# A change to a kernel

A Trainium2 kernel in raw Bass. Each change is traced through the code before it is run; then its result is given, and at the end why.

## The inputs

From the reference program:

~~~python
D_MODEL = 1024
BATCH = 1
SEQ = 256
DEPTH = 2
DEC_BATCH = 8
DEC_SEQ = 8
PAST_LEN = 2048
PAGE_SIZE = 128
GM_WIDTH = 1024
GM_GROUPS = 4
GM_GROUP_DIM = GM_WIDTH // GM_GROUPS
GM_CHUNK = 128
HG_HEADS = 8
HG_DK = 128
HG_DV = 128
HG_WIDTH = HG_HEADS * HG_DK
HG_CHUNK = 64
D_FF = 2816
N_EXPERTS = 8
TOP_K = 2
D_FF_EXPERT = 2816
N_DENSE = (DEPTH + 1) // 2
N_MOE = DEPTH // 2
IN_COLS = 2 * GM_WIDTH + 4 * HG_WIDTH + 2 * D_MODEL
EPS = 1e-6
kernel_name = "hybrid_gmlp_hgrn2_decoder_step"
_drawn_inputs = setup_inputs
def setup_inputs(seed: int = 0) -> dict:
    key = jax.random.key(seed)
    ks = jax.random.split(key, 40)
    nrm = lambda k, shape, s: jax.random.normal(k, shape, jnp.float32) * s
    d = D_MODEL
    return {
        "x_prompt": nrm(ks[0], (BATCH, SEQ, d), 1.0),
        "x_sample": nrm(ks[1], (DEC_BATCH, DEC_SEQ, d), 1.0),
        "c_prompt": nrm(ks[2], (BATCH, d), 1.0),
        "c_sample": nrm(ks[3], (DEC_BATCH, d), 1.0),
        "state_hgrn": nrm(ks[4], (DEPTH, DEC_BATCH, HG_HEADS, HG_DK, HG_DV), 0.5),
        "w_in": nrm(ks[5], (DEPTH, d, IN_COLS), d ** -0.5),
        "gm_ln_w": 1.0 + nrm(ks[6], (DEPTH, GM_WIDTH), 0.02),
        "gm_ln_b": nrm(ks[7], (DEPTH, GM_WIDTH), 0.02),
        "gm_ws": nrm(ks[8], (DEPTH, GM_GROUPS, GM_CHUNK, GM_CHUNK), GM_CHUNK ** -0.5),
        "gm_bs": 1.0 + nrm(ks[9], (DEPTH, GM_GROUPS, GM_CHUNK), 0.02),
        "hg_lb_raw": nrm(ks[10], (DEPTH, HG_WIDTH), 0.5),
        "hg_norm_w": 1.0 + nrm(ks[11], (DEPTH, HG_DV), 0.02),
        "w_branch_a": nrm(ks[12], (DEPTH, GM_WIDTH, d), GM_WIDTH ** -0.5),
        "w_branch_b": nrm(ks[13], (DEPTH, HG_WIDTH, d), HG_WIDTH ** -0.5),
        "w_out": nrm(ks[14], (DEPTH, d, d), d ** -0.5),
        "w_ada": nrm(ks[15], (DEPTH, d, 6 * d), 0.5 * d ** -0.5),
        "b_ada": nrm(ks[16], (DEPTH, 6 * d), 0.02),
        "norm_pre_mix": 1.0 + nrm(ks[17], (DEPTH, d), 0.02),
        "norm_post_mix": 1.0 + nrm(ks[18], (DEPTH, d), 0.02),
        "norm_pre_ffn": 1.0 + nrm(ks[19], (DEPTH, d), 0.02),
        "norm_post_ffn": 1.0 + nrm(ks[20], (DEPTH, d), 0.02),
        "w_ffn_gate": nrm(ks[21], (N_DENSE, d, D_FF), d ** -0.5),
        "w_ffn_up": nrm(ks[22], (N_DENSE, d, D_FF), d ** -0.5),
        "w_ffn_down": nrm(ks[23], (N_DENSE, D_FF, d), D_FF ** -0.5),
        "w_router": nrm(ks[24], (N_MOE, d, N_EXPERTS), d ** -0.5),
        "b_router": nrm(ks[25], (N_MOE, N_EXPERTS), 0.01),
        "w_exp_gate": nrm(ks[26], (N_MOE, N_EXPERTS, d, D_FF_EXPERT), d ** -0.5),
        "w_exp_up": nrm(ks[27], (N_MOE, N_EXPERTS, d, D_FF_EXPERT), d ** -0.5),
        "w_exp_down": nrm(ks[28], (N_MOE, N_EXPERTS, D_FF_EXPERT, d), D_FF_EXPERT ** -0.5),
    }
def setup_inputs(seed=0):
    import zlib
    import numpy as np
    out = dict(_drawn_inputs(seed))
    spreads = {}
    factors = {'gm_ln_w': 7.736,
     'gm_ln_b': 8.885,
     'gm_bs': 10.394,
     'hg_norm_w': 3.793,
     'norm_post_mix': 2.731,
     'norm_post_ffn': 3.095,
     'b_router': 2.852}
    for name, (base, spread) in spreads.items():
        noise = np.random.default_rng([zlib.crc32(name.encode()), seed]).standard_normal(out[name].shape)
        drawn = base * np.exp(spread * noise) if base else spread * noise
        out[name] = __import__('jax').numpy.asarray(drawn.astype(out[name].dtype))
    for name, factor in factors.items():
        out[name] = (out[name] * factor).astype(out[name].dtype)
    return out
~~~

## The kernel

This version passes the check below. Parts that the changes do not touch are left out, as marked.

~~~python
from contextlib import ExitStack
import numpy as np
import concourse.bass as bass
from concourse import mybir
F32 = mybir.dt.float32
F32R = mybir.dt.float32r
I32 = mybir.dt.int32
U8 = mybir.dt.uint8
U32 = mybir.dt.uint32
ALU = mybir.AluOpType
ACT = mybir.ActivationFunctionType
AX = mybir.AxisListType
P = 128
D = 1024
KD = D // P
TP = 256
NS, LS = 8, 8
TS = NS * LS
T = TP + TS
SEQS = 1 + NS
TT = 3
# ... lines 22 to 24 left out
KF = FF // P
NE = 8
# ... lines 27 to 31 left out
EXTRA = 4
JOBS = NE + EXTRA
GROUPS = [(0, 512), (1024, 512), (2048, 384)]
GPAIRS = KD * len(GROUPS)
PAIRS = GPAIRS + KF // 2
HI_RING, RAW_RING = 5, 7
TQ = T // 4
AHEAD = 2
def side_units():
# ... lines 41 to 48 left out
    for p in range(PAIRS):
        plan[p] = [(number + i, what, k) for i, (what, k) in enumerate(units[p])]
        number += len(units[p])
    return plan, number
SIDE, JAUX = side_units()
assert JAUX % 2 == 0
FILLS = {28: 0, 30: 1}
HM_TILES = (2, 0, 1)
HM_BANKS = ((4, 5, 6), (2, 1, 4))
TABLE_PAIRS = {17: 0, 20: 1, 22: 2, 25: 3, 28: 4}
# ... lines 59 to 64 stand in the diff
TURNED = {tile_at(k)[0]: s for units in SIDE.values() for s, what, k in units if what == "turn"}
PARTS = ["f", "q", "v", "i", "u", "g", "A", "ga", "gb", "B", "O"]
COL = {"u": 0, "v": 1024, "q": 2048, "f": 3072, "i": 4096, "g": 5120, "ga": 6144, "gb": 7168}
RIDES = {("ga", 0): [(0, "o", 0), (9, "norm", 0)],
         ("ga", 1): [(0, "o", 1), (4, "within", 0), (9, "norm", 1)],
         ("ga", 2): [(0, "o", 2), (4, "read", 0), (9, "norm", 2), (10, "step", 0), (12, "step", 1)],
         ("ga", 3): [(0, "o", 3), (4, "read", 1), (9, "norm", 3), (10, "step", 2), (12, "step", 3)],
         ("gb", 0): [(0, "read", 2), (4, "step", 4), (6, "step", 5), (8, "read", 3), (12, "step", 6), (14, "step", 7)],
         ("gb", 1): [(0, "read", 4), (4, "step", 8), (6, "step", 9), (8, "read", 5), (12, "step", 10), (14, "step", 11)],
         ("gb", 2): [(0, "read", 6), (4, "read", 7), (8, "spread", 0), (9, "spread", 1), (10, "step", 12), (12, "step", 13),
                     (14, "spread", 2), (15, "spread", 3)],
         ("gb", 3): [(1, "norm", 4), (6, "step", 14), (10, "step", 15)]}
# ... lines 77 to 86 left out
SH1, SC1, G1, SH2, SC2, G2 = range(6)
# ... lines 88 to 147 left out
class Seen:
    def __init__(self, eng):
        self.eng, self.n = eng, {}
    def next(self, sem):
        self.n[id(sem)] = self.n.get(id(sem), 0) + 1
        self.eng.wait_ge(sem, self.n[id(sem)])
# ... lines 154 to 157 left out
    def step(self, ins, sem):
        ins.then_inc(sem, 1)
        self.next(sem)
def build(nc, a, out):
    ctx = ExitStack()
    with ctx:
        sems = {}
        def sem(name):
            if name not in sems:
                sems[name] = ctx.enter_context(nc.semaphore(name))
            return sems[name]
        low = (nc.sbuf_base + 31) // 32 * 32
        def at(name, shape, dt, offset):
            return nc.alloc_sbuf_tensor_at(name, shape, dt, offset=low + offset, align_bytes=16)
        RING = 0
        O_X = 73728
        O_H1 = O_X + 10240
# ... lines 175 to 179 left out
        O_I = O_K + 10240
        O_V = O_I + 12288
        O_A = O_V + 12288
# ... lines 183 to 194 left out
        X = at("x", [P, KD, T], F32, O_X)
# ... lines 196 to 223 left out
        SA = at("sa", [P, KD, T], F32, O_A)
# ... lines 225 to 229 left out
        XTM = at("xtm", [P, TT, D], F32, O_I)
# ... lines 231 to 240 left out
        O_R = RING + 8 * D * RAW_RING
# ... lines 242 to 247 left out
        SG = at("sg", [P, 2, 512], F32, O_R + 2560)
        YEL = at("yel", [P, D], F32R, O_R + 6656)
        YEH = at("yeh", [P, D], F32R, O_R + 10752)
        PTS = at("pts", [P, T], F32R, O_R + 14848)
# ... lines 252 to 257 stand in the diff
        S1 = at("s1", [P, TT, NE], F32, R0 + 320)
        S2 = at("s2", [P, TT, NE], F32, R0 + 416)
        SEL = at("sel", [P, TT, NE], F32, R0 + 512)
        WT = at("wt", [P, TT, NE], F32, R0 + 608)
        PR = at("pr", [P, TT, 4], F32, R0 + 704)
        POS = at("pos", [P, TT, NE], F32, R0 + 768)
        CNT = at("cnt", [P, 8, NE], F32, R0 + 864)
        POSJ = at("posj", [P, TT, JOBS + 1], F32, R0 + 1184)
        WJ = at("wj", [P, TT, JOBS + 1], F32, R0 + 1376)
        OH = at("oh", [P, 3, EXTRA, NE], F32, O_H1 + 16384)
        JT = at("jt", [P, EXTRA, TT, NE], F32, O_H1 + 16768)
        PRE = at("pre", [P, 3, 16], F32, O_H1 + 17152)
        JR = at("jr", [P, EXTRA, TT], F32, O_H1 + 17344)
        XI = at("xi", [1, 8], I32, R0 + 1824)
        XF = at("xf", [P, 8], F32, R0 + 1856)
        o = O_M
        CF = at("cf", [P, C_N], F32, o)
        CSF = at("csf", [P, KD, SEQS], F32, o + 7952)
        ROOT1 = at("root1", [P, 1], F32, o + 8288)
        EPST = at("epst", [P, 1], F32, o + 8304)
        MARK = at("mark", [P, 7], F32, o + 8320)
        CM = at("cm", [P, 8, P], U8, o + 2112)
        ONESR = at("ones", [P, P], F32R, o + 3136)
        ONES = ONESR[:, :].bitcast(F32)
        MOD = at("mod", [P, ADA_SLOTS * KD, SEQS], F32, o + 3648)
# ... lines 283 to 288 left out
        AM = at("am", [P, KD, SEQS], F32, o + 12512)
# ... lines 290 to 302 left out
        PS = ctx.enter_context(nc.psum_tensor("ps", [P, 8, 512], F32))
        ident = CF[:, C_ID:C_ID + P]
# ... lines 305 to 319 left out
        sq_made, sq_used, ms_made, std_made = sem("sq_made"), sem("sq_used"), sem("ms_made"), sem("std_made")
        dve_step = sem("dve_step")
        x_ready = sem("x_ready")
# ... lines 323 to 326 left out
        m_aux_in, m_aux_out, p_made, gt_hi = sem("m_aux_in"), sem("m_aux_out"), sem("p_made"), sem("gt_hi")
        m_tile, xe_in, xe_out, y_hi = sem("m_tile"), sem("xe_in"), sem("xe_out"), sem("y_hi")
        xe_hi, idx_made, xg_in, hd_stored = sem("xe_hi"), sem("idx_made"), sem("xg_in"), sem("hd_stored")
# ... lines 330 to 347 left out
        def _(sp):
# ... lines 349 to 352 left out
            def load_unit(n):
# ... lines 354 to 371 left out
                if n >= RAW_UNITS:
                    sp.wait_ge(unit_used, n - RAW_UNITS + 1)
# ... lines 374 to 376 left out
            for n in range(len(UNITS)):
                load_unit(n)
                for s in range(3):
                    first = last[s] + RAW_UNITS - 1
                    if n == first and s != 1:
                        sp.wait_ge(sem("on_made"), s // 2 + 1)
# ... lines 383 to 385 left out
            def load_job(job, e, first=False):
# ... lines 387 to 389 left out
                for n in range(PAIRS):
                    if not (first and n < RAW_RING):
                        sp.wait_ge(m_used, job * PAIRS + (n - RAW_RING + 1))
# ... lines 393 to 401 left out
                    if first and n == RAW_RING - 1:
                        for i, t in enumerate(HM_TILES):
                            rows = P if t < 2 else TS
                            sp.wait_ge(sem("hm0_out"), i + 1)
                            sp.wait_ge(sem("hm1_out"), i + 1)
                            sp.dma_start(HD[1 + P * t:1 + P * t + rows, :], HMF[0:rows, t, :]).then_inc(hd_stored, 16)
            sp.wait_ge(unit_used, len(UNITS))
            sp.wait_ge(psum_out, CHUNKS)
            load_job(0, 0, first=True)
            with sp.Fori(1, NE) as job:
                load_job(job, job)
            sp.wait_ge(sem("routed"), 1)
            extra = sp.value_load(XI[0:1, 4:5], min_val=0, max_val=EXTRA)
            with sp.Fori(0, EXTRA) as k:
# ... lines 416 to 429 stand in the diff
            V = nc.vector
            made_lo = [0]
            def lo_until(n):
# ... lines 433 to 439 left out
            def modulation(g, bank=7):
                see.next(turned)
# ... lines 442 to 453 left out
            def pause_turned(s):
                modulation(PAUSE_GROUPS[s])
# ... lines 456 to 463 left out
            def st(ins):
                see.step(ins, dve_step)
            def v3(t):
                return t[:, 0:KD * T].rearrange("p (k t) -> p k t", k=KD)
            nsq = [0]
            def stats_dve(n, size, tiles, rows=P):
                nsq[0] += tiles
                dve.wait_ge(sq_used, nsq[0])
# ... lines 472 to 474 left out
                see.step(V.reciprocal(RSTD[0:rows, 0:n], RST[0:rows, 0:n]), dve_step if rows == P else sem("heads_rstd"))
            def rstd_dve(bank, lows=None):
                nsq[0] += KD
                see.next(std_made)
                V.reciprocal(RSTD[:, 0:TQ], RST[:, 0:TQ]).then_inc(sem("recip_made"), 1)
                if lows is not None:
                    lo_until(lows)
                see.next(sem("rstd_spread"))
                return PS[:, bank, 0:T]
            def seq(m):
                return m[:, :, 1:SEQS].unsqueeze(3).broadcast_to([P, m.shape[1], NS, LS])
            def samples(t):
                return t[:, :, TP:T].rearrange("p k (s t) -> p k s t", s=NS)
# ... lines 488 to 533 left out
            def gate_dve(l, w, kind):
                g = mod_tile(l, kind)
                dve.wait_ge(ada_made, made_group(l, kind))
                see.step(V.tensor_tensor(AM[:, :, :], MOD[:, g:g + KD, :],
                                         VEC[:, 1, w + 8 * l:w + 8 * l + 8].unsqueeze(2).broadcast_to([P, KD, SEQS]),
                                         ALU.mult), sem("gate_made"))
            def gated(d):
                return see.note(V.tensor_scalar(SA[:, d, 0:TP], SA[:, d, 0:TP], AM[:, d, 0:1], None, ALU.mult), dve_step)
# ... lines 542 to 549 left out
            def post_norm_dve(c=None):
                rb = rstd_dve(4)
                made = []
                for q in range(5):
                    s, p = slice(2 * q, 2 * q + 2), slice(2 * q - 2, 2 * q)
                    if q == 3 and c is not None:
                        dve.wait_ge(psum_out, c + 1)
                        dve.wait_ge(dve_step, gated_samples(3))
                    if q < 4:
                        made.append(see.note(V.tensor_tensor(SA[:, s, :], SA[:, s, :], over_k(rb, 2),
                                                             ALU.mult), dve_step))
                    if q:
                        dve.wait_ge(dve_step, made[q - 1])
                        V.tensor_tensor(X[:, p, :], X[:, p, :], SA[:, p, :], ALU.add).then_inc(x_ready, 2)
                        see.n[id(x_ready)] = see.n.get(id(x_ready), 0) + 2
# ... lines 565 to 936 left out
            def m_lo_part(job, n):
                w = 4 * GROUPS[n % PAIRS // KD][1] if n % PAIRS < GPAIRS else 2 * D
                dve.wait_ge(m_hi, job * PAIRS + (n + 1))
                V.tensor_tensor(MLO[:, n % RAW_RING, 0:w], MRAW[:, n % RAW_RING, 0:w],
                                MHI[:, n % HI_RING, 0:w].bitcast(F32), ALU.subtract).then_inc(m_lo, 1)
# ... lines 942 to 946 left out
            def picked(src):
                see.step(V.tensor_copy(IW[:, :], src), sem("iw_made"))
# ... lines 949 to 953 left out
            for i in range(TT):
                dve.wait_ge(sem("hm_in"), i + 1)
                V.tensor_copy(*hm_unit(i, 0)).then_inc(sem("hm0_out"), 1)
            st(V.memset(LG[:, :, :], 0.0))
            dve.wait_ge(sem("wr_in"), 32)
            see.next(sem("lg_in"))
# ... lines 960 to 974 left out
            see.step(V.memset(SEL[TS:P, 2, :], 0.0), sem("sel_made"))
# ... lines 976 to 980 left out
            see.next(sem("top_exp"))
# ... lines 982 to 987 left out
            see.next(sem("pos_in"))
# ... lines 989 to 994 left out
            V.tensor_copy(WJ[:, :, 0:NE], WT[:, :, :])
            V.memset(POSJ[:, :, JOBS:], -1.0)
            st(V.memset(WJ[:, :, JOBS:], 0.0))
# ... lines 998 to 1012 stand in the diff
                else:
                    st(V.tensor_copy(XF[:, 4:5], CNT[:, 5, NE - 1:NE]))
                    V.tensor_copy(XI[0:1, 0:5], XF[0:1, 0:5]).then_inc(sem("routed"), 1)
                    see.next(sem("routed"))
# ... lines 1017 to 1035 left out
            def extra_slots():
# ... lines 1037 to 1040 left out
                st(V.tensor_reduce(JR[:, :, :], JT[:, :, :, :], AX.X, ALU.add))
                st(V.tensor_scalar(POSJ[:, :, NE:NE + EXTRA].rearrange("p t k -> p k t"), JR[:, :, :], -1.0, None, ALU.add))
            def extra_weights():
                n = [P, EXTRA, TT, NE]
                st(V.tensor_tensor(JT[:, :, :, :], WT[:, :, :].unsqueeze(1).broadcast_to(n),
                                   OH[:, 0].unsqueeze(2).broadcast_to(n), ALU.mult))
                st(V.tensor_reduce(JR[:, :, :], JT[:, :, :, :], AX.X, ALU.add))
                V.tensor_copy(WJ[:, :, NE:NE + EXTRA].rearrange("p t k -> p k t"), JR[:, :, :])
                st(V.tensor_tensor(OH[:, 2], OH[:, 0], CF[:, C_IOTA8:C_IOTA8 + 8].unsqueeze(1).broadcast_to([P, EXTRA, NE]),
# ... lines 1050 to 1055 stand in the diff
                        for i in range(2):
                            dve.wait_ge(gate_out, job * 6 + (2 * (p // KD) + i + 1))
                            if i == 0:
                                dve.wait_ge(m_tile, job * 9 + (3 * (p // KD) + 2))
                            else:
                                dve.wait_ge(m_used, job * PAIRS + (p + 1))
                            V.tensor_tensor(SG[:, i, 0:w], SG[:, i, 0:w],
                                            PS[:, GROUP_BANKS[p // KD][2 * i + 1], 0:w], ALU.mult)\
                                .then_inc(prod_made, 1)
                    if p == PAIRS - 1:
                        for h in range(2):
                            dve.wait_ge(y_hi, job * 2 + (h + 1))
                            ins = V.scalar_tensor_tensor(YEL[:, 512 * h:512 * h + 512], PS[:, DOWN_BANKS[h], :], SW[:, 0:1],
# ... lines 1069 to 1076 stand in the diff
                        dve.wait_ge(y_made, job + 1)
                        V.tensor_copy(SW[:, :], IW[:, 0:1])
                    if p - 1 in FILLS:
                        low_fill(FILLS[p - 1], job * 2 + (2 + FILLS[p - 1]))
                    for s, what, k in SIDE[p]:
                        bank = 4 + s % 2
                        if what == "combine":
                            dve.wait_ge(m_aux_in, job * JAUX + (s + 1))
                            V.tensor_tensor(SA[:, k, :], SA[:, k, :], PS[:, bank, 0:T], ALU.add)\
                                .then_inc(m_aux_out, 1)
                        elif what == "turn":
                            f0, nf = tile_at(k)
                            dve.wait_ge(gt_hi, job * 6 + (k + 1))
                            V.tensor_tensor(GTL[:, f0:f0 + nf, :],
                                            PS[:, bank, 0:nf * P].rearrange("p (k n) -> p k n", k=nf),
                                            GTH[:, f0:f0 + nf, :].bitcast(F32), ALU.subtract)\
                                .then_inc(m_aux_out, 1)
                        elif what == "place":
                            dve.wait_ge(m_aux_in, job * JAUX + (s + 1))
                            V.tensor_copy(PTS[:, :], PS[:, bank, 0:T]).then_inc(m_aux_out, 1)
                        else:
                            dve.wait_ge(m_aux_in, job * JAUX + (s + 1))
                            V.tensor_copy(IW[:, :], PS[:, bank, 0:2]).then_inc(m_aux_out, 1)
                            dve.wait_ge(m_aux_out, job * JAUX + (AHEAD + s + 1))
# ... lines 1101 to 1109 left out
            extra = dve.value_load(XI[0:1, 4:5], min_val=0, max_val=EXTRA)
            with dve.Fori(0, EXTRA) as k:
                with dve.If(k < extra):
                    job_dve(k + NE)
# ... lines 1114 to 1136 stand in the diff
            A = nc.scalar
            made_hi = [0]
            def hi_until(n):
                while made_hi[0] < min(n, len(SPLIT)):
# ... lines 1141 to 1145 left out
                    A.activation(WHI[:, h % HI_UNITS, 0:w], RAW[:, u % RAW_UNITS, 0:w], ACT.Copy).then_inc(hi_made, 1)
                    made_hi[0] += 1
            def rows_done(at_):
                if at_ in ROWS_AT and ROWS_AT[at_][1] == KD - 2:
                    act.wait_ge(unit_used, ROWS_AT[at_][2] + 2)
                    A.activation(ROWS[:, :], PS[:, 7, 0:CW], ACT.Copy).then_inc(rows_out, 1)
# ... lines 1152 to 1154 left out
            nsq = [0]
            def square(src):
                if nsq[0] >= 4:
                    act.wait_ge(sq_used, nsq[0] - 3)
                A.activation(square_slot(nsq[0]), src, ACT.Square).then_inc(sq_made, 1)
                nsq[0] += 1
            def root(n, rows=P):
                see.next(ms_made)
                A.activation(RST[0:rows, 0:n], RST[0:rows, 0:n], ACT.Sqrt).then_inc(std_made, 1)
            def root_quarters():
                act.wait_ge(sq_used, nsq[0])
                A.activation(RST[:, 0:TQ], PS[:, 6, 0:TQ], ACT.Sqrt, bias=EPST[:, 0:1], scale=1.0 / D).then_inc(std_made, 1)
            def out_chunk(c, k):
# ... lines 1168 to 1173 left out
                if k < 3:
                    A.activation(SA[:, 2 * k:2 * k + 2, :], PS[:, 2 * j:2 * j + 2, 0:T], ACT.Copy).then_inc(psum_out, 1)
                else:
                    see.next(sem("gate_made"))
                    root_quarters()
                    for m in range(2):
                        A.activation(SA[:, 2 * k + m, 0:TP], PS[:, 2 * j + m, 0:TP], ACT.Copy,
                                     scale=AM[:, 2 * k + m, 0:1])
# ... lines 1182 to 1184 left out
            def pause_rows(s):
                act.wait_ge(sem("pause_made"), 2 * s + 2)
                A.activation(ROWSP[:, :], PS[:, 7, 0:CW], ACT.Copy).then_inc(rows_out, 1)
            def square_x(number):
                for d in range(KD):
                    if number:
                        act.wait_ge(x_ready, KD * (number - 1) + d + 1)
# ... lines 1192 to 1228 left out
            for i in range(4):
# ... lines 1230 to 1234 left out
                for d in range(2 * i, 2 * i + 2):
                    see.next(sem("xr_made"))
                    A.activation(v3(H1H)[:, d, 0:TP], HT[:, d, 0:TP], ACT.Identity,
                                 bias=MOD[:, mod_tile(0, SH1) + d, 0:1]).then_inc(sem("h_hi"), 1)
            hi_until(HI_UNITS)
            for l in range(DEPTH):
# ... lines 1241 to 1311 left out
                def alone(n):
                    if n >= 3:
                        act.wait_ge(aux_out, mark["st", l, n - 3])
                    A.activation(IM[:, n % 3, :], IT[:, 2, 512 * (n % 2):512 * (n % 2) + 512], ACT.Copy,
                                 scale=CF[:, C_SEQ + n // 2:C_SEQ + n // 2 + 1]).then_inc(sem("im_made"), 1)
# ... lines 1317 to 1334 left out
                for k in range(4):
# ... lines 1336 to 1344 left out
                    if k == 3:
                        act.wait_ge(sem("on_made"), l + 1)
                        act.wait_ge(aux_out, mark["spread", l, 3])
                        for d in range(0, KD, 2):
                            A.activation(v3(H1H)[:, d:d + 2, :], HT[:, d:d + 2, :], ACT.Copy).then_inc(sem("h_hi"), 1)
# ... lines 1350 to 1353 left out
                for k in range(4):
# ... lines 1355 to 1358 left out
                    A.activation(v3(H2H)[:, 2 * k:2 * k + 2, :], SA[:, 2 * k:2 * k + 2, :],
                                 ACT.Copy).then_inc(sem("merged_hi"), 1)
# ... lines 1361 to 1366 left out
                if l == 0:
                    pause_rows(0)
                    states_stored(act, 0)
                    for i in range(11):
                        for j in range(2):
# ... lines 1372 to 1375 left out
                            A.activation(T1[:, j], banks(j), (ACT.Silu, ACT.Copy)[j]).then_inc(psum_out, 1)
                            hi_next(c)
                        act.wait_ge(sem("ffn_prod"), i + 1)
                        A.activation(PRH[:, 2 * i:2 * i + 2, :], T2[:, :, :], ACT.Copy).then_inc(sem("ffn_hi"), 1)
# ... lines 1380 to 1386 left out
            def m_hi_part(job, n):
                w = 4 * GROUPS[n % PAIRS // KD][1] if n % PAIRS < GPAIRS else 2 * D
                act.wait_ge(m_raw[n % RAW_RING], job * (32 * (PAIRS // RAW_RING)) + 32 * (n // RAW_RING + 1))
                if n >= HI_RING:
                    act.wait_ge(m_used, job * PAIRS + (n - HI_RING + 1))
                A.activation(MHI[:, n % HI_RING, 0:w], MRAW[:, n % RAW_RING, 0:w], ACT.Copy).then_inc(m_hi, 1)
            def gathered(k, number):
                act.wait_ge(xe_in, number + 1)
                A.activation(XEH[:, 4 * k:4 * k + 4, :],
                             PS[:, FILL_BANKS[k], :].rearrange("p (k n) -> p k n", k=4), ACT.Copy).then_inc(xe_hi, 1)
            for i in range(TT):
                act.wait_ge(sem("hm_in"), TT + i + 1)
                A.activation(*hm_unit(i, 1), ACT.Copy).then_inc(sem("hm1_out"), 1)
            pause_rows(2)
            see.next(sem("top_made"))
# ... lines 1402 to 1412 stand in the diff
                        w = GROUPS[p // KD][1]
                        for i in range(2):
                            act.wait_ge(m_tile, job * 9 + (3 * (p // KD) + 1 + 2 * i))
                            A.activation(SG[:, i, 0:w], PS[:, GROUP_BANKS[p // KD][2 * i], 0:w],
                                         ACT.Silu).then_inc(gate_out, 1)
                    if p == PAIRS - 1:
                        act.wait_ge(m_used, job * PAIRS + PAIRS)
# ... lines 1420 to 1427 stand in the diff
                            f0, nf = tile_at(k)
                            act.wait_ge(m_aux_in, job * JAUX + (s + 1))
                            A.activation(GTH[:, f0:f0 + nf, :],
                                         PS[:, 4 + s % 2, 0:nf * P].rearrange("p (k n) -> p k n", k=nf), ACT.Copy)\
# ... lines 1432 to 1434 left out
            with act.Fori(0, NE) as job:
                job_act(job)
            act.wait_ge(sem("routed"), 1)
            extra = act.value_load(XI[0:1, 4:5], min_val=0, max_val=EXTRA)
# ... lines 1439 to 1452 stand in the diff
            small = sem("small_in")
            pool.dma_start(CF[:, :], a["const_f"]).then_inc(small, 16)
            vec = sem("vec_in")
            pool.dma_start(VR[0:96, 0, :], a["b_ada"].rearrange("l (j p) -> (l j) p", p=P)).then_inc(vec, 16)
            for n, k in enumerate(("norm_pre_mix", "norm_post_mix", "norm_pre_ffn", "norm_post_ffn", "hg_lb_raw")):
# ... lines 1458 to 1460 left out
            pool.memset(ONES[:, :], 1.0).then_inc(sem("ones_set"), 1)
            see.step(pool.memset(MARK[:, :], 0.0), sem("mark_zero"))
            pool.memset(MARK[:, 3:4], 1.0).then_inc(sem("mark_set"), 1)
            pool.memset(EPST[:, :], EPS).then_inc(sem("eps_set"), 1)
# ... lines 1465 to 1470 left out
            see.next(sem("mask_made"))
            for l in range(DEPTH):
# ... lines 1473 to 1476 left out
                pool.dma_start(LNW[:, :], a["gm_ln_w"][l:l + 1, :].broadcast_to([P, D])).then_inc(sem("ln_in"), 16)
                pool.dma_start(LNB[:, :], a["gm_ln_b"][l:l + 1, :].broadcast_to([P, D])).then_inc(sem("ln_in"), 16)
                pool.dma_start(WSR[:, :, :], a["gm_ws"][l].rearrange("g t s -> t g s")).then_inc(ws_in, 16)
                pool.dma_start(WSRR[:, :, :], a["gm_ws_r"][l].rearrange("g t s -> t g s")).then_inc(ws_in, 16)
                see.next(sem("wsrs_zero"))
# ... lines 1482 to 1484 left out
                if l:
                    pool.wait_ge(x_ready, 2 * KD)
                see.step(pool.memset(BGS[:, :], 0.0), sem("bs_zero"))
                for g in range(G4):
# ... lines 1489 to 1492 left out
                    pool.dma_start(BGS[32 * g:32 * g + 2, TP:T].rearrange("p (s t) -> p s t", s=NS),
                                   row[:, 0:LS].unsqueeze(1).broadcast_to([2, NS, LS])).then_inc(bs_in, 16)
                see.step(pool.memset(IT[TS:P, 2, :], 0.0), sem("it_zero"))
# ... lines 1496 to 1500 left out
                see.next(sem("v_ready"))
                pool.dma_start(out["v"][l].rearrange("s t d -> (s t) d"), VT[0:TS, 2, :]).then_inc(sem("v_stored"), 16)
                pool.wait_ge(sem("level_made"), 8 * l + 2)
                see.step(pool.memset(KTM[TS:P, 2, :], 0.0), sem("ktm_zero"))
# ... lines 1505 to 1517 left out
                pool.dma_start(out["sp"][l, 0].rearrange("h k v -> k h v"), ST[:, 1]).then_inc(sem("sp_stored"), 16)
# ... lines 1519 to 1546 left out
        def _(pe):
# ... lines 1548 to 1555 left out
            def stat(first, last, n=T, src=None):
# ... lines 1557 to 1564 left out
                else:
                    for c in range(4):
                        ins = M.matmul(PS[32 * c:32 * c + 32, 6, 0:TQ], ONES[:, 0:32],
                                       square_slot(counts["sq"] - 1)[:, c * TQ:(c + 1) * TQ], start=first, stop=last,
                                       skip_group_check=True)
                ins.then_inc(sq_used, 1)
            def spread_rstd(bank):
                counts["spread"] += 1
                pe.wait_ge(sem("recip_made"), counts["spread"])
                for c in range(4):
                    ins = M.matmul(PS[:, bank, c * TQ:(c + 1) * TQ],
                                   CF[:, C_ID + 32 * c:C_ID + 32 * c + 1].broadcast_to([P, P]), RSTD[:, 0:TQ],
                                   start=True, stop=True, skip_group_check=True)
                ins.then_inc(sem("rstd_spread"), 1)
# ... lines 1579 to 1586 left out
            def warm(n, bank):
                for _ in range(n):
                    M.matmul(PS[:, bank, 0:T], ONES[:, :], CF[:, 0:T], start=True, stop=True)
            def stats(tiles=range(KD)):
                for k in tiles:
                    stat(k == 0, k == KD - 1)
# ... lines 1593 to 1658 left out
            def tokens(parts, l):
                def one(c, j, n):
# ... lines 1661 to 1664 left out
                    for part in range(2):
# ... lines 1666 to 1673 left out
                        for k in range(4 * part, 4 * part + 4):
                            M.matmul(place(2), both(k), w[0][:, k % 4 * CW:(k % 4 + 1) * CW], start=(k == 0), stop=False,
                                     skip_group_check=True)
# ... lines 1677 to 1730 left out
            for l in range(DEPTH):
# ... lines 1732 to 1743 left out
                def scores(units):
                    for k in range(units):
                        b = aux()
                        for h in range(4 if k < 4 else 8):
                            if k < 4:
                                hh, t0, n = 4 * (k % 2) + h, P * (k // 2), P
                            else:
                                hh, t0, n = h, TP, TS
# ... lines 1752 to 1796 left out
                for k in range(4):
# ... lines 1798 to 1805 left out
                    for m in range(2):
# ... lines 1807 to 1809 left out
                        M.matmul(o_[:, 0:T], ONESR[32 * g:32 * g + 2, :], BGSR[32 * g:32 * g + 2, :], start=True, stop=False,
                                 skip_group_check=True)
                        M.matmul(o_[:, 0:P], VT[:, 0, s], WST[:, g, :], start=False, stop=False, skip_group_check=True)
                        M.matmul(o_[:, P:TP], VT[:, 1, s], WSTR[:, g, :], start=False, stop=False, skip_group_check=True)
                        ins = M.matmul(o_[:, TP:T], VT[0:TS, 2, s], WSS[:, g, :], start=False, stop=True,
                                       skip_group_check=True)
# ... lines 1816 to 1970 left out
            def hm(i, h):
                t = HM_TILES[i]
                n, t0 = (P if t < 2 else TS), P * t
# ... lines 1974 to 1991 left out
            for i in range(TT):
                if i == 2:
                    pe.wait_ge(sem("hm0_out"), 1)
# ... lines 1995 to 1999 left out
            for e in range(TT):
                ins = M.matmul(PS[:, 1, 8 * e + 8:32].rearrange("p (t e) -> p t e", e=NE), ONES[:, :],
                               SEL[:, e:e + 1, :].broadcast_to([P, TT - e, NE]), start=False, stop=(e == TT - 1),
                               skip_group_check=True)
# ... lines 2004 to 2006 left out
            def fill(k):
                for d in range(4):
                    s = slice((4 * k + d) * P, (4 * k + d + 1) * P)
                    ins = M.transpose(PS[:, FILL_BANKS[k], d * P:(d + 1) * P], XG[:, s], ident)
# ... lines 2011 to 2015 left out
            def combine(d, bank):
                o_, s = PS[:, bank, 0:T], slice(d * P, (d + 1) * P)
                M.matmul(o_, YEH[:, s], PTS[:, :], start=True, stop=False)
# ... lines 2019 to 2030 stand in the diff
                    return MHI[:, p % HI_RING, :], MLO[:, p % RAW_RING, :]
                def lo_ready(p):
                    pe.wait_ge(m_lo, job * PAIRS + (p + 1))
                def gate_up(p, halves):
                    g, k, w = p // KD, p % KD, GROUPS[p // KD][1]
                    hi_, lo_ = pair(p)
                    for i in halves:
                        for j in range(2):
                            s = slice((2 * j + i) * w, (2 * j + i + 1) * w)
# ... lines 2040 to 2051 left out
                for p in range(PAIRS):
                    pe.wait_ge(m_hi, job * PAIRS + (p + 1))
# ... lines 2054 to 2067 left out
                    else:
                        kfs = range(2 * (p - GPAIRS), 2 * (p - GPAIRS) + 2)
                        for kf in kfs:
                            if kf == 0:
                                pe.wait_ge(prod_made, job * 6 + 4)
                            if kf in TURNED:
                                pe.wait_ge(m_aux_out, job * JAUX + (AHEAD + 1 + TURNED[kf]))
# ... lines 2075 to 2086 left out
                    for s, what, k in SIDE[p]:
                        bank = 4 + s % 2
                        pe.wait_ge(m_aux_out, job * JAUX + (AHEAD + s - 1))
# ... lines 2090 to 2102 left out
                        ins.then_inc(m_aux_in, 1)
# ... lines 2104 to 2109 left out
                job_pe(job)
            pe.wait_ge(sem("routed"), 1)
            extra = pe.value_load(XI[0:1, 4:5], min_val=0, max_val=EXTRA)
            with pe.Fori(0, EXTRA) as k:
# ... lines 2114 to 2134 stand in the diff
          "b_router", "w_exp_gate", "w_exp_up", "w_exp_down"]
OUTPUTS = {"yp": (1, TP, D), "ys": (NS, LS, D), "sp": (DEPTH, 1, HEADS, P, P), "ss": (DEPTH, NS, HEADS, P, P),
           "v": (DEPTH, NS, LS, D)}
def kernel(**inputs):
# ... lines 2139 to 2155 left out
~~~

## The check

Each version is built for the chip and then run in the instruction-level simulator with its race detector on. The run must end, and the outputs must be finite and agree with the reference within bounds. A version can fail by a data race, a semaphore race, a deadlock, NaN or inf, wrong values, a read of memory that it has not written, or a refusal by the build. The simulator fills memory that was never written with NaN and refuses most reads of bytes that still belong to an earlier tile.

## Change 1, to the kernel above

~~~diff
--- before.py
+++ after.py
@@ -59,6 +59,10 @@
 GROUP_BANKS = [(0, 1, 2, 3), (6, 7, 2, 3), (0, 1, 6, 7)]
 DOWN_BANKS = (2, 3)
 FILL_BANKS = (6, 7)
+GT_BANKS = ((2, 3), (5, 1))
+Z_BANKS = ((0, 1), (4, 5), (6, 7))
+XT_BANKS = ((2, 3), (0, 1), (4, 5))
+LAST_TILES = [(t, h) for t in range(3) for h in range(2)]
 def tile_at(t):
     c0, w = GROUPS[t // 2]
     return (c0 + w * (t % 2)) // P, w // P
@@ -252,6 +256,10 @@
         SPARE = at("spare", [P, 1], F32, O_R + 2304)
         R0 = O_R + 320
         LG = at("lg", [P, TT, NE], F32, R0)
+        ZS = at("zs", [P, 2, TT], F32, R0)
+        ZT = at("zt", [P, TT], F32, R0 + 32)
+        GT = at("gt", [P, 2, D], F32, O_H1)
+        GE = at("ge", [P, KD, TS], F32, O_H1 + 8192)
         TOPV = at("topv", [P, TT, 8], F32, R0 + 96)
         TOPI = at("topi", [P, TT, 8], U32, R0 + 192)
         TOPF = at("topf", [P, TT, 2], F32, R0 + 288)
@@ -416,14 +424,16 @@
                 with sp.If(k < extra):
                     e = sp.value_load(XI[0:1, bass.ds(k, 1)], min_val=0, max_val=NE - 1)
                     load_job(k + NE, e)
-            for n in range(HI_RING):
+            for n in range(HI_RING - 2):
                 sp.wait_ge(m_used, extra * PAIRS + (NE * PAIRS + n - RAW_RING + 1))
                 for j in range(2):
                     sp.dma_start(MRAW[:, n, D * j:D * (j + 1)], wg[0, 0:P, 0:D]).then_inc(m_raw[n], 16)
+            for t in range(2):
+                sp.wait_ge(sem("y_out"), 2 * t + 2)
+                sp.dma_start(out["yp"][0, P * t:P * t + P, :], XTM[:, t, :]).then_inc(sem("y_stored"), 16)
             sp.wait_ge(sem("y_out"), 2 * TT)
-            sp.dma_start(out["yp"][0].rearrange("(t p) d -> p t d", p=P), XTM[:, 0:2, :]).then_inc(sem("y_stored"), 16)
             sp.dma_start(out["ys"].rearrange("s t d -> (s t) d"), XTM[0:TS, 2, :]).then_inc(sem("y_stored"), 16)
-            sp.wait_ge(sem("y_stored"), 32)
+            sp.wait_ge(sem("y_stored"), 48)
         @block.vector
         def _(dve):
             see = Seen(dve)
@@ -998,15 +1008,16 @@
             choose(0)
             dve.wait_ge(sem("pick_in"), 1)
             picked(PS[:, 0, 0:2])
+            pause_turned(2)
+            gate_dve(1, 48, G2)
+            dve.wait_ge(hd_stored, 16 * TT)
+            V.tensor_copy(GE[:, :, :].rearrange("p k (s t) -> p k s t", s=NS), seq(AM)).then_inc(sem("ge_made"), 1)
             m_lo_part(0, 0)
             m_lo_part(0, 1)
-            pause_turned(2)
             for k in range(2):
                 low_fill(k, k)
             dve.wait_ge(m_aux_out, 2)
             V.memset(SW[:, :], 0.0).then_inc(y_made, 1)
-            m_lo_part(0, 2)
-            m_lo_part(0, 3)
             def tables(part):
                 if part < 4:
                     (first_table, owners, extra_slots, extra_weights)[part]()
@@ -1050,6 +1061,8 @@
                                    ALU.mult))
                 st(V.tensor_reduce(XF[:, 0:EXTRA], OH[:, 2], AX.X, ALU.add))
             def job_dve(job, first=False):
+                m_lo_part(job, 2)
+                m_lo_part(job, 3)
                 for p in range(PAIRS):
                     if p < GPAIRS and p % KD == KD - 1:
                         w = GROUPS[p // KD][1]
@@ -1069,8 +1082,7 @@
                                                          YEH[:, 512 * h:512 * h + 512].bitcast(F32),
                                                          ALU.mult, ALU.subtract)
                         ins.then_inc(y_made, 1)
-                        m_lo_part(job, p + HI_RING - 2)
-                    if p != PAIRS - 2:
+                    if p < PAIRS - 2:
                         m_lo_part(job, p + HI_RING - 1)
                     if p == 0:
                         dve.wait_ge(sem("iw_made"), 1)
@@ -1114,23 +1126,24 @@
             dve.wait_ge(m_aux_out, extra * JAUX + (NE * JAUX + AHEAD))
             dve.wait_ge(xe_out, extra * 2 + (NE * 2 + 2))
             V.tensor_copy(SPARE[:, 0:1], SW[:, :]).then_inc(idx_made, EXTRA)
-            gate_dve(1, 48, G2)
-            sq0 = nsq[0]
-            for d in range(KD):
-                dve.wait_ge(m_aux_in, extra * JAUX + (NE * JAUX + d + 1))
-                V.tensor_tensor(SA[:, d, :], SA[:, d, :], PS[:, 4 + d % 2, 0:T], ALU.add).then_inc(m_aux_out, 1)
-                if d >= 2:
-                    dve.wait_ge(sq_made, sq0 + d - 1)
-                    gated(d - 2)
-            for d in range(KD - 2, KD):
-                dve.wait_ge(sq_made, sq0 + d + 1)
-                gated(d)
-            st(V.tensor_tensor(samples(SA), samples(SA), seq(AM), ALU.mult))
-            post_norm_dve()
-            for t in range(TT):
-                dve.wait_ge(sem("y_in"), TT + t + 1)
+            see.step(V.memset(ZS[:, :, :], 0.0), sem("zs_zero"))
+            dve.wait_ge(sem("gt_out"), 4)
+            for t, h in LAST_TILES:
+                n, g = (P, 0) if t < 2 else (TS, 1)
+                see.next(sem("z_in"))
+                V.tensor_tensor(XTM[0:n, t, 512 * h:512 * h + 512], PS[0:n, Z_BANKS[t][h], :],
+                                GT[0:n, g, 512 * h:512 * h + 512], ALU.mult).then_inc(sem("z_gated"), 1)
+            dve.wait_ge(sem("z_squared"), len(LAST_TILES))
+            see.step(V.tensor_tensor(ZT[:, :], ZS[:, 0, :], ZS[:, 1, :], ALU.add), sem("z_summed"))
+            see.next(sem("z_root"))
+            st(V.reciprocal(ZT[:, :], ZT[:, :]))
+            dve.wait_ge(sem("z_gated"), len(LAST_TILES))
+            for t, h in LAST_TILES:
                 n = P if t < 2 else TS
-                V.tensor_copy(XTM[0:n, t, 512:1024], PS[0:n, 4 + t, :]).then_inc(sem("y_out"), 1)
+                see.next(sem("xt_in"))
+                V.scalar_tensor_tensor(XTM[0:n, t, 512 * h:512 * h + 512], XTM[0:n, t, 512 * h:512 * h + 512],
+                                       ZT[0:n, t:t + 1], PS[0:n, XT_BANKS[t][h], :], ALU.mult, ALU.add)\
+                    .then_inc(sem("y_out"), 1)
         @block.scalar
         def _(act):
             see = Seen(act)
@@ -1402,11 +1415,18 @@
             A.activation(PR[:, :, 0:1], PR[:, :, 0:1], ACT.Exp).then_inc(sem("top_exp"), 1)
             for n in range(3):
                 m_hi_part(0, n)
+            act.wait_ge(hd_stored, 16 * TT)
+            act.wait_ge(sem("gt_in"), 1)
+            for g in range(2):
+                for h in range(2):
+                    n = (P, TS)[g]
+                    A.activation(GT[0:n, g, 512 * h:512 * h + 512], PS[0:n, GT_BANKS[g][h], :], ACT.Copy)\
+                        .then_inc(sem("gt_out"), 1)
             for k in range(2):
                 gathered(k, k)
-            for n in range(3, HI_RING):
-                m_hi_part(0, n)
             def job_act(job):
+                m_hi_part(job, 3)
+                m_hi_part(job, 4)
                 A.activation(SPARE[:, 0:1], ONES[:, 0:1], ACT.Silu)
                 for p in range(PAIRS):
                     if p < GPAIRS and p % KD == KD - 1:
@@ -1420,8 +1440,7 @@
                         for h in range(2):
                             A.activation(YEH[:, 512 * h:512 * h + 512], PS[:, DOWN_BANKS[h], :], ACT.Copy,
                                          scale=SW[:, 0:1]).then_inc(y_hi, 1)
-                        m_hi_part(job, p + HI_RING - 1)
-                    if p != PAIRS - 2:
+                    if p < PAIRS - 2:
                         m_hi_part(job, p + HI_RING)
                     for s, what, k in SIDE[p]:
                         if what == "turn":
@@ -1439,14 +1458,15 @@
             with act.Fori(0, EXTRA) as k:
                 with act.If(k < extra):
                     job_act(k + NE)
-            for d in range(KD):
-                act.wait_ge(m_aux_out, extra * JAUX + (NE * JAUX + AHEAD + d + 1))
-                square(SA[:, d, :])
-            root_quarters()
-            for t in range(TT):
+            A.activation(ROOT1[:, :], ONES[:, 0:1], ACT.Sqrt)
+            see.next(sem("zs_zero"))
+            for i, (t, h) in enumerate(LAST_TILES):
                 n = P if t < 2 else TS
-                act.wait_ge(sem("y_in"), t + 1)
-                A.activation(XTM[0:n, t, 0:512], PS[0:n, (0, 1, 3)[t], :], ACT.Copy).then_inc(sem("y_out"), 1)
+                act.wait_ge(sem("z_in"), i + 1)
+                A.activation(SG[0:n, h, :], PS[0:n, Z_BANKS[t][h], :], ACT.Square, accum_out=ZS[0:n, h, t:t + 1])\
+                    .then_inc(sem("z_squared"), 1)
+            see.next(sem("z_summed"))
+            A.activation(ZT[:, :], ZT[:, :], ACT.Sqrt, bias=EPST[:, 0:1], scale=1.0 / D).then_inc(sem("z_root"), 1)
         @block.gpsimd
         def _(pool):
             see = Seen(pool)
@@ -2019,12 +2039,22 @@
                 return M.matmul(o_, YEL[:, s], PTS[:, :], start=False, stop=True)
             pe.wait_ge(p_made, 1)
             pick(PS[:, 0, 0:2]).then_inc(sem("pick_in"), 1)
-            warm(8, 3)
+            pe.wait_ge(sem("gate_made"), 4)
+            pe.wait_ge(sem("ge_made"), 1)
+            pe.wait_ge(sem("hm0_out"), TT)
+            for g in range(2):
+                for d in range(KD):
+                    gate = GE[:, d, :] if g else AM[:, d, 0:1].broadcast_to([P, P])
+                    ins = M.matmul(PS[0:(P, TS)[g], GT_BANKS[g][d // 4], d % 4 * P:(d % 4 + 1) * P], gate, ident,
+                                   start=True, stop=True, skip_group_check=True)
+            ins.then_inc(sem("gt_in"), 1)
+            warm(3, 4)
             pe.wait_ge(xg_in, 16)
             for k in range(2):
                 if k:
                     pe.wait_ge(ada_made, len(ADA_GROUPS))
                 fill(k)
+            pe.wait_ge(sem("gt_out"), 4)
             def job_pe(job):
                 pe.wait_ge(xe_out, job * 2 + 2)
                 def pair(p):
@@ -2114,21 +2144,27 @@
                 with pe.If(k < extra):
                     job_pe(k + NE)
             pe.wait_ge(xe_out, extra * 2 + (NE * 2 + 2))
-            warm(4, 7)
+            pe.wait_ge(m_aux_out, extra * JAUX + (NE * JAUX + AHEAD))
+            for t, h in LAST_TILES:
+                n, t0 = (P if t < 2 else TS), P * t
+                for d in range(4):
+                    M.matmul(PS[0:n, Z_BANKS[t][h], d * P:(d + 1) * P], SA[:, 4 * h + d, t0:t0 + n], ident,
+                             start=(d == 0), stop=False, skip_group_check=True)
             pe.wait_ge(y_made, extra + (NE + 1))
-            for d in range(KD):
-                pe.wait_ge(m_aux_out, extra * JAUX + (NE * JAUX + AHEAD + d - 1))
-                combine(d, 4 + d % 2).then_inc(m_aux_in, 1)
-            stats()
-            spread_rstd(4)
-            warm(13, 7)
-            for h in range(2):
-                pe.wait_ge(x_ready, 3 * KD + 4 * h + 4)
-                for t in range(TT):
-                    b, n, t0 = (4 + t if h else (0, 1, 3)[t]), (P if t < 2 else TS), P * t
-                    for d in range(4):
-                        ins = M.transpose(PS[0:n, b, d * P:(d + 1) * P], X[:, 4 * h + d, t0:t0 + n], ident)
-                    ins.then_inc(sem("y_in"), 1)
+            for t, h in LAST_TILES:
+                n, t0, s = (P if t < 2 else TS), P * t, slice(512 * h, 512 * h + 512)
+                M.matmul(PS[0:n, Z_BANKS[t][h], :], PTS[:, t0:t0 + n], YEH[:, s], start=False, stop=False,
+                         skip_group_check=True)
+                M.matmul(PS[0:n, Z_BANKS[t][h], :], PTS[:, t0:t0 + n], YEL[:, s], start=False, stop=True,
+                         skip_group_check=True).then_inc(sem("z_in"), 1)
+            for i, (t, h) in enumerate(LAST_TILES):
+                n, t0 = (P if t < 2 else TS), P * t
+                if t:
+                    pe.wait_ge(sem("z_gated"), i - 1)
+                    pe.wait_ge(sem("z_squared"), i - 1)
+                for d in range(4):
+                    ins = M.transpose(PS[0:n, XT_BANKS[t][h], d * P:(d + 1) * P], X[:, 4 * h + d, t0:t0 + n], ident)
+                ins.then_inc(sem("xt_in"), 1)
 INPUTS = ["x_prompt", "x_sample", "c_prompt", "c_sample", "state_hgrn", "w_in", "gm_ln_w", "gm_ln_b", "gm_ws", "gm_bs",
           "hg_lb_raw", "hg_norm_w", "w_branch_a", "w_branch_b", "w_out", "w_ada", "b_ada", "norm_pre_mix",
           "norm_post_mix", "norm_pre_ffn", "norm_post_ffn", "w_ffn_gate", "w_ffn_up", "w_ffn_down", "w_router",
~~~

### Trace

1. The diff, in order.
- Constants: `GT_BANKS`, `Z_BANKS`, `XT_BANKS`, `LAST_TILES`.
- SBUF: `ZS` at R0, `ZT` at R0+32, `GT` at O_H1 (8192 bytes), `GE` at O_H1+8192 (2048 bytes).
- SP: dummy loads 5 to 3; the output goes in three DMAs with `y_stored` 48.
- DVE start: `pause_turned(2)` and `gate_dve` move up, `GE` is added, `m_lo_part` 2 and 3 move into `job_dve`; the prefetch condition changes.
- DVE end: token-major gate, rstd and residual add.
- ACT: `GT` evacuation, `m_hi_part` 3 and 4 inside the job, `Square` with `accum_out`, `Sqrt` of `ZT`.
- PE: gate spread into banks 2, 3, 5, 1; `z` in banks 0, 1, 4, 5, 6, 7; X transposed into 2, 3, 0, 1, 4, 5.

2. Hi prefetch. PAIRS = 24 + 22/2 = 35, divisible by 5 and 7. `if p < PAIRS - 2: m_hi_part(job, p + HI_RING)` ends at p=32 with n=37, the next job's 2; the next job starts with 3 and 4. Nothing is skipped or doubled. For n=3, `if n >= HI_RING` is false, so what protects MHI slot 3, last used by n=33? ACT passed `act.wait_ge(m_used, job * PAIRS + PAIRS)` at p=34. Slot 4 is covered too. After the last job only n=0, 1, 2 were prefetched, matching `range(HI_RING - 2)` = 3 loads of 32 increments each.

3. Lo prefetch. p=32 makes n=36, the next job's 1; 2 and 3 follow at its start, and p=0 makes 4. MLO slot 2 was last used by pair 30 of the job before. `m_lo_part(job, 2)` waits for `m_hi` 3 of this job, and that hi part (n=37) waited for `m_used` 33, so pair 30 is finished. Slot 3 follows a full `m_used`. Both are safe.

4. Can the delayed parts deadlock? At p=0 and 1 of a new job, PE has lo 0 and 1. For pair 2 it needs DVE past p=34 of the old job: DVE needs `y_hi`, which needs `m_used` 35, already given. DVE at p=0 needs hi 4, which ACT issues at job start after raw slot 4, whose load waits for a pair of the previous job. No cycle appears.

5. Start sequence. DVE waits `hd_stored` 48; SP issues those stores at n=6 of the first job, where `first and n < RAW_RING` skips `m_used`, after `hm0_out` and `hm1_out`. ACT does hi 0 to 2, then waits `hd_stored` and `gt_in`. PE waits `gate_made` 4 and `ge_made`. `gate_dve` is called twice per layer with two layers, hence 4, the last being this call; ACT's `see.next(sem("gate_made"))` needs only earlier ones. DVE's `m_lo_part` 0 and 1 need hi 2, issued before ACT blocks. The modulation needs `pause_rows(2)`, earlier on ACT; the PE turning lines are left out, but the pass had `ada_made` complete before `fill(1)`. This sequence moves forward.

6. Banks of the gate spread. Banks 2 and 1 held `hm1` tiles read by ACT. `ge_made` follows `hd_stored`, which follows `hm1_out` 3. Bank 5 held an `hm0` tile, covered by `hm0_out` 3. Bank 1 also held the counts; DVE passed `see.next(sem("pos_in"))` and its readers long before `ge_made`. `warm(3, 4)` touches bank 4, whose hm reads are covered the same way. Jobs start only after `gt_out` 4, so banks 1, 2, 3 and 5 are free for them.

7. Values of `GT`. `matmul(out, gate, ident)` gives out[m,n] = gate of channel n for token m. AM broadcast gives the prompt gate on 128 rows; GE gives 64 sample columns, so 64 rows. Each block is a separate start on disjoint columns, and a start clears bits, not data, as the Trainium skill's PSUM page says. Is `GT` intact through the jobs? `OH` begins at O_H1+16384, above 10240. Other tenants of O_H1 are in left-out lines, and no printed line shows a clash.

8. End, PE. It waits for the final `m_aux_out`, so SA holds all combines and `PTS` is placed; banks 0, 1, 4 to 7 were evacuated by then, with `xe_out` covering 6 and 7. d=0 starts a bank, d=1 to 3 find clear bits and overwrite, then `PTS`×`YEH` and `YEL` accumulate over 512 columns. The product is the old one with operands swapped. `y_made` orders YEH and YEL. Numerically this is SA plus the last job.

9. End, X transposes. t=0 uses banks 2 and 3, released by `y_made`. i=2 writes bank 0 after `z_gated` 1 and `z_squared` 1; i=3 bank 1 after 2; i=4 bank 4 (z index 2) after 3; i=5 bank 5 after 4. All match. X itself is no longer changed at the end, so the dropped `x_ready` waits protected only a removed write.

10. End, DVE and ACT. `ZS` is cleared and `zs_zero` waited; rows 64 to 127 of tile 2 stay 0, so the root stays finite. ZS and ZT share bytes with `LG`, dead since routing. `z_squared` 6, `z_summed` 1, `z_root` 1 form a chain, and `reciprocal` is under `st`. The statistic is taken before gating, as before; output = gated × rstd + X. `scalar_tensor_tensor` has a single PSUM tensor input, which is legal. SG is written by ACT after `z_in`, when PE's last reads of its products are over.

11. Both DVE's multiply and ACT's `Square` wait for the same `z_in` and read the same Z bank, with nothing ordering them. Is that a conflict? The Trainium skill's PSUM page says ScalarE-read with VectorE-read of one bank and quadrant raises `PSUM_COLLISION` on the chip. The accesses are both reads, so no byte differs by order; whether the simulator's detector counts such a pair is not shown. This stays open as a real hazard on silicon.

12. SP: DVE raises `y_out` in tile order 2, 4, 6; waits 2, 4, 6; three DMAs give 48. One engine alone raises it now. The `XTM` write follows `z_in`, after all job matmuls.

13. Weighing. Counts, rings, banks and values agree. The riskiest access is the simultaneous read of a Z bank by ACT and DVE; the later overwrite of it is closed by the `z_gated` and `z_squared` waits. An unseen tenant of O_H1 is the other risk. The forecast is a pass, with a PSUM bank conflict as the likeliest failure.

Verdict before the run: it passes the check (chance of passing: 69 in 100).

### Result

The version failed with a data race.

~~~text
PsumBankConflict: PSUM bank conflict (core 0): Activation READ(ps) and the earlier DVE READ(ps) both use PSUM bank 0, partitions 0-31, and nothing orders them: the earlier instruction is DVE instruction #1663 and engine Activation is only synchronized with DVE instructions through #1662.
Prior Instruction I-4420 : DVE TensorTensor wait:S[z_in]>=1 out=[dt.float32@xtm_108_set:[[3072, 128], [1, 512]]] in=[dt.float32@ps_set:[[4096, 128], [1, 512]], dt.float32@gt_133_set:[[2048, 128], [1, 512]]] op=AluOpType.mult  update:S[z_gated]++1
Current Instruction I-6533 : ACT Activation wait:S[z_in]>=1 out=[dt.float32@sg_125_set:[[1024, 128], [1, 512]], dt.float32@zs_131_set:[[6, 128], [1, 1]]] in=[dt.float32@ps_set:[[4096, 128], [1, 512]], 0, 1, 0] func=ActivationFunctionType.Square  update:S[z_squared]++1
~~~

## Trying a fix

Step 11 found this fault. DVE #1663, I-4420, is the first `z_gated` multiply; ACT I-6533 is the first `Square`. Both wait only for `z_in` 1 and read bank 0. The repair must order each pair; ACT waiting for `z_gated` `i + 1` does so for all six.

~~~diff
--- before.py
+++ after.py
@@ -1464,4 +1464,7 @@
                 n = P if t < 2 else TS
                 act.wait_ge(sem("z_in"), i + 1)
+                act.wait_ge(sem("z_gated"), i + 1)
+                if i > 1:
+                    act.wait_ge(sem("z_squared"), i - 1)
                 A.activation(SG[0:n, h, :], PS[0:n, Z_BANKS[t][h], :], ACT.Square, accum_out=ZS[0:n, h, t:t + 1])\
                     .then_inc(sem("z_squared"), 1)
~~~

DVE raises `z_gated` in tile order and needs no square before its sixth multiply, so no cycle forms and every bank has one reader at a time. The extra `z_squared` wait orders the reuse of each `SG` half, two squares apart, should same-engine overwrites be checked. No counts or space change. The remaining risk is a fault hidden in the final root, transposes or an unseen tenant over `GT`, which the run had not yet compared; a pass is the likelier outcome. Chance of passing: 85 in 100.

The patched version passed the check.

The pass confirms that `act.wait_ge(sem("z_gated"), i + 1)` cures the conflict in all six tiles; the patched version was not run on a chip. It gives up ACT squaring a tile while DVE multiplies that same tile. The added `z_squared` wait orders the reuse of an `SG` half. No run tested that wait alone, so its need is not proven. PE's `z_gated` wait before the X transposes is now implied by its `z_squared` wait and may stay.

## Why change 1 failed

The deciding rule is in the Trainium skill's PSUM page: two engines may not touch one bank and quadrant at once, two reads included. A shared wait on PE's increment releases both readers and orders neither.

Before the change no such pair arose at the end. DVE alone read the combine banks, ACT squared from `SA` in SBUF, and the final evacuation gave ACT banks 0, 1, 3 and DVE banks 4, 5, 6.

A chip would be exposed to harm: the page measured ScalarE-read with VectorE-read raising `PSUM_COLLISION`, with readers mostly getting wrong data. This kernel's overlap on a chip was not run.

The trace in hindsight. Step 11 found the exact pair and the page's rule and kept the hazard open, but it argued: "The accesses are both reads, so no byte differs by order". The same page contradicts that, since colliding readers mostly get wrong data. It also left open whether the checker counts two reads. Step 13 then forecast a pass against its own finding.

In the jobs DVE waits for `y_hi` before reading `DOWN_BANKS`, which ACT reads first. DVE needs that wait for `YEH` in any case, but it also keeps the two readers of the bank apart. At the new end neither the multiply nor the `Square` reads what the other makes from the tile, so no data wait did this.

Step 6 concludes that bank 3 is free but names earlier readers only for banks 1, 2, 4 and 5. No fault is shown there. The ring counts recount correctly: 32 + 5 = 37 is the next job's 2, and slot 3 was last used by 33. The other risk named, an unseen tenant of O_H1, concerns `GT`, which the patched version keeps at that offset and passes with.

To carry over. When a change lets two engines access one PSUM bank in the same quadrant, look for an order between the two accesses, even if both only read or they touch different columns; a shared wait on the producer's semaphore does not order them.
